# A change to a kernel

A Trainium2 kernel in raw Bass. Each change is traced through the code before it is run; then its result is given, and at the end why.

## The inputs

From the reference program:

~~~python
D_MODEL = 2048
BATCH = 1
SEQ = 256
DEPTH = 2
N_A_LAYERS = DEPTH // 2
N_B_LAYERS = DEPTH - N_A_LAYERS
HEAD_DIM = 128
ROT_DIM = HEAD_DIM // 4
ROPE_THETA = 500000.0
NORM_EPS = 1e-6
NEG_INF = -1e30
A_PATTERNS = ((128, 1), (512, 4), (2048, 16))
N_A_GROUPS = len(A_PATTERNS)
A_HEADS = 8
A_GROUP_WIDTH = A_HEADS * HEAD_DIM
A_QKV_WIDTH = N_A_GROUPS * 3 * A_GROUP_WIDTH
BAND_BLOCK = 128
B_HEADS = 8
B_QK_WIDTH = B_HEADS * 2 * HEAD_DIM
B_V_DIM = 2 * HEAD_DIM
B_V_WIDTH = B_HEADS * B_V_DIM
Q_BLOCK = 128
D_FF = 4 * D_MODEL
N_MOD = 6
kernel_name = "yoco_dilated_diffattn_adaln_trunk"
~~~

The reference program's inputs, by name, type and shape:

~~~text
x: float32 [1, 256, 2048]
c: float32 [1, 2048]
positions: int32 [1, 256]
ada_w: float32 [2, 2048, 12288]
ada_b: float32 [2, 12288]
norm_g: float32 [2, 2, 2048]
a_w_qkv: float32 [1, 2048, 9216]
a_q_gain: float32 [1, 3, 128]
a_k_gain: float32 [1, 3, 128]
a_w_o: float32 [1, 1024, 2048]
kv_ada_w: float32 [2048, 4096]
kv_ada_b: float32 [4096]
kv_norm_g: float32 [2048]
kv_w_k: float32 [2048, 2048]
kv_w_v: float32 [2048, 2048]
kv_k_gain: float32 [2, 128]
b_w_q: float32 [1, 2048, 2048]
b_q_gain: float32 [1, 2, 128]
b_lambda: float32 [1, 4, 128]
b_subln_g: float32 [1, 256]
b_w_o: float32 [1, 2048, 2048]
mlp_w1: float32 [2, 2048, 8192]
mlp_w2: float32 [2, 8192, 2048]
~~~

## The kernel

This version passes the check below. Parts that the changes do not touch are left out, as marked.

~~~python
import math
from contextlib import ExitStack
import numpy as np
import concourse.bass as bass
from concourse import mybir
P = 128
SEQ = 256
T = SEQ // P
D = 2048
KT = D // P
NC = 512
PK = 2
PIECES = KT // PK
SLOTS = 6
ADA_SLOTS = 2
HD = 128
HEADS_A = 8
GROUPS = 3
# ... lines 19 to 26 left out
MAPS = 4
# ... lines 28 to 40 left out
    def up(self, k=1):
        self.n += k
        return self.n
# ... lines 44 to 51 left out
FIRST_PIECES = 4
# ... lines 53 to 57 left out
DRAIN = 2
HOLD = 4
ADA_WO = after((0, 2), (0, 2), (0,), first=1)
# ... lines 61 to 68 left out
def trunk(nc, x_in, vecs_in, pos_in, gain_rot_in, gain_cols_in, subg_in, lamb_in, ada_in, bias_cols_in, bias_rows_in, w_in, out):
    ctx = ExitStack()
    with ctx:
        def sb(name, shape, dt=F32):
            return ctx.enter_context(nc.sbuf_tensor(name, shape, dt))
# ... lines 74 to 87 left out
        hT_hi = sb("hT_hi", [P, KT, T * P], F32R)
        hT_lo = sb("hT_lo", [P, KT, T * P], F32R)
# ... lines 90 to 119 left out
        corr8 = sb("corr8", [P, 8])
        d8 = sb("d8", [P, 8])
        r8 = sb("r8", [P, 8])
        m_old = sb("m_old", [P, 2, 8])
        den = sb("den", [P, 2, 8])
        rden = sb("rden", [P, 16])
# ... lines 126 to 154 left out
        tr = [ctx.enter_context(nc.psum_tensor(f"tr{b}", [P, NC], F32)) for b in range(2)]
        sc = ctx.enter_context(nc.psum_tensor("sc", [P, NC], F32))
        ov = ctx.enter_context(nc.psum_tensor("ov", [P, NC], F32))
        sta = st_a[:, :].rearrange("p (t n) -> p t n", t=T)
        stb = st_b[:, :].rearrange("p (t n) -> p t n", t=T)
        stx = st_x[:, :].rearrange("p (t n) -> p t n", t=T)
# ... lines 161 to 163 left out
        head_out = work[:, :].rearrange("p (h t e) -> p h t e", t=T, e=2 * HD)
# ... lines 165 to 169 left out
        mm_done = sem("mm_done")
# ... lines 171 to 176 left out
        tr_free = [sem(f"tr_free{b}") for b in range(2)]
        vec_full, col_full, row_full = sem("vec_full"), sem("col_full"), sem("row_full")
        hT_full, mid_full, qk_full, pt_full = sem("hT_full"), sem("mid_full"), sem("qk_full"), sem("pt_full")
# ... lines 180 to 183 left out
        ov_full, ov_free = sem("ov_full"), sem("ov_free")
        rms_done, rstd_done, scaled, roped = sem("rms_done"), sem("rstd_done"), sem("scaled"), sem("roped")
        staged, staged_v = sem("staged"), sem("staged_v")
# ... lines 187 to 189 left out
        smx_done, p_done, mix_done = sem("smx_done"), sem("p_done"), sem("mix_done")
        sub_rms, den_inv = sem("sub_rms"), sem("den_inv")
# ... lines 192 to 200 left out
        def _(sp):
# ... lines 202 to 207 left out
            def ada_piece():
                n["ada"].up()
                s = (n["ada"].n - 1) % ADA_SLOTS
                if n["ada"].n == 2 * KT + 1:
                    sp.wait_ge(ada_mm, 2 * KT)
                sp.wait_ge(ada_used, n["ada"].n)
                sp.dma_start(ada_raw[:, s, :], av[n["ada"].n - 1]).then_inc(ada_in[s], 16)
# ... lines 215 to 219 left out
            def chunk(ch, pieces=PIECES, ada=()):
                for j in range(pieces):
                    weight_piece()
                    if (ch, j) in ada:
                        ada_piece()
# ... lines 225 to 278 left out
            rows = out.rearrange("(t p) d -> p t d", p=P)
# ... lines 280 to 287 left out
        def _(pe):
            n = Counts()
            def claim_tr(b):
                n[f"tr{b}"].up()
                pe.wait_ge(tr_free[b], n[f"tr{b}"].n)
            def claim_main(par):
                n[f"ro{par}"].up()
                pe.wait_ge(read_out[par], n[f"ro{par}"].n)
            def gemm(par, pairs, hi, lo, side=None, ready=None):
                claim_main(par)
                for j in range(pairs):
# ... lines 299 to 303 left out
                    for k in range(PK):
                        kt = PK * j + k
# ... lines 306 to 315 left out
            def piece(par, pairs, hi, lo, j, s, tiles):
                for k in range(PK):
                    kt, wc = PK * j + k, cols(k, NC)
# ... lines 319 to 325 left out
            def next_piece():
                n["w"].up()
                pe.wait_ge(lo_done, n["w"].n)
                return (n["w"].n - 1) % SLOTS
            def unit(u):
                b = u % 2
                claim_tr(b)
                ready = (staged_v, staged)[b]
# ... lines 334 to 354 left out
            def gemm_arrive(par):
# ... lines 356 to 366 left out
                for j, s in held:
                    pe.wait_ge(hT_split, made + HOLD + j + 1)
                    piece(par, PIECES, hT_hi, hT_lo, j, s, (1,)).then_inc(mm_done, 1)
                    claim_tr(j % 2)
                    pe.wait_ge(staged, n["staged"].up())
                    pair_transposes(j % 2, lambda k, t: stx[:, j % 2, (t * PK + k) * P:(t * PK + k + 1) * P]
                                    ).then_inc(hT_full, 1)
                for j in range(HOLD, PIECES):
                    s = next_piece()
                    pe.wait_ge(hT_split, made + HOLD + j + 1)
                    piece(par, PIECES, hT_hi, hT_lo, j, s, range(T)).then_inc(mm_done, 1)
            def pair_transposes(b, source):
                for k in range(PK):
                    for t in range(T):
                        at = k * T * P + t * P
                        last = pe.transpose(tr[b][:, at:at + P], source(k, t), ident[:, :])
                return last
            def build(pairs=PIECES, source=None, modulate=True, ahead=4, between=0):
                first, made, made_split = [n["tr0"].n, n["tr1"].n], [0], n["split"].n
                n["split"].up(pairs if modulate else 0)
                def transposes():
# ... lines 388 to 390 left out
                    if source is None:
                        n["staged"].up()
                        pe.wait_ge(staged, n["staged"].n)
# ... lines 394 to 396 left out
                    last.then_inc(hT_full, 1)
                def ready(j):
                    if modulate:
                        pe.wait_ge(hT_split, made_split + j + 1)
                    else:
                        late = between if j >= pairs - 2 else 0
                        pe.wait_ge(tr_free[j % 2], first[j % 2] + j // 2 + 2 + late)
# ... lines 404 to 418 left out
            def sum_rows(quarter):
                def step():
                    if quarter == 0:
                        n["ada"].up(KT)
                        pe.wait_ge(ada_used, n["ada"].n + ADA_SLOTS)
                    claim_tr(quarter % 2)
                    pe.matmul(tr[quarter % 2][:, :], ones[:, :], acc_rows[:, quarter, :], start=True,
                              stop=True).then_inc(row_full, 1)
                return step
# ... lines 428 to 434 left out
            def scores(m, q0=0):
                def step():
                    if m == 0:
                        for b in range(2):
                            pe.wait_ge(tr_free[b], n[f"tr{b}"].n + 1)
                    pe.wait_ge(sc_free, n["sc"].up())
                    q, k = qT[:, q0 + m, :], kT[:, m, :]
                    pe.matmul(sc[:, 0:P], q[:, 0:P], k[:, 0:P], start=True, stop=True)
                    pe.matmul(sc[:, P:3 * P], q[:, P:2 * P], k[:, :], start=True, stop=True).then_inc(sc_full, 1)
                return step
            def p_transposes(i, m, ready, name):
                def step():
                    pe.wait_ge(ready, n[name].up())
                    claim_tr(i)
                    for c in range(3):
                        last = pe.transpose(tr[i][:, c * P:(c + 1) * P], sm[:, m, c * P:(c + 1) * P], ident[:, :])
                    last.then_inc(pt_full, 1)
# ... lines 452 to 457 left out
            def wait_pt(i, later=0):
                pe.wait_ge(tr_free[i], n[f"tr{i}"].n + 1 - later)
            def values_ready(par, back):
                pe.wait_ge(read_out[par], n[f"ro{par}"].n + 1 - back)
            def pv_pair(pair, par, back):
                def step():
                    pe.wait_ge(ov_free, n["ov"].up())
                    values_ready(par, back)
                    for i in range(2):
                        wait_pt(i)
                        last = pv(i, HD, 2 * HD * i, (2 * pair + i) * HD)
                    last.then_inc(ov_full, 1)
                return step
            def pv_head(h, back, later=0):
                def step():
                    pe.wait_ge(ov_free, n["ov"].up())
                    values_ready(1, back)
                    wait_pt(h, later)
                    pv(h, 2 * HD, 0, h * 2 * HD).then_inc(ov_full, 1)
                return step
            def attn_a(par, back):
                pt = [[p_transposes(i, 2 * pair + i, p_done, "p") for i in range(2)] for pair in range(2)]
                return ({m: [scores(m)] for m in range(MAPS)},
                        {0: pt[0], 1: [pv_pair(0, par, back)], 2: pt[1], 3: [pv_pair(1, par, back)]})
# ... lines 482 to 485 left out
            def also(side, *others):
                side = {j: list(steps) for j, steps in side.items()}
                for other in others:
                    for j, steps in other.items():
                        side[j] = side.get(j, []) + list(steps)
                return side
            def halves(sum_of, j):
                return {j: [sum_of(0), sum_of(1)], j + 1: [sum_of(2), sum_of(3)]}
            def all_of(*sides):
                for side in sides:
# ... lines 496 to 501 stand in the diff
            pe.wait_ge(vec_in, 16)
            claim_tr(0)
            pe.transpose(tr[0][:, 0:96], cols_in[0:96, :], ident[0:96, 0:96]).then_inc(vec_full, 1)
            def first_columns(j, a):
                i = FIRST_PIECES * j + a
# ... lines 507 to 509 left out
                for k in range(FIRST_PIECES - PE_TILES[a], FIRST_PIECES):
                    kt = FIRST_PIECES * a + k
# ... lines 512 to 523 left out
            def first_transposes(j):
                claim_tr(0)
                pe.wait_ge(staged, n["staged"].up())
                pair_transposes(0, lambda k, t: stx[:, j % 2, (t * PK + k) * P:(t * PK + k + 1) * P]).then_inc(hT_full, 1)
            def first_piece(j, part):
# ... lines 529 to 546 left out
                last.then_inc(mm_done, 1)
# ... lines 548 to 568 left out
            def group(g, last):
                shift_sums = [{5: [sum_columns(0), sum_columns(1)]}, {0: [sum_columns(2), sum_columns(3)]}]
                scale_sums = [{5: [sum_columns(0, gate), sum_columns(1, gate)]},
                              {0: [sum_columns(2, gate), sum_columns(3, gate)]}]
                if g:
                    gemm(1, *h, side=also(attn_a(1, 1)[1], qk, scale_sums[0] if g == 2 else {}))
                    gemm(0, *h, side=also(scale_sums[1] if g == 2 else {}, qk, shift_sums[0] if g == 1 else {}))
                    gemm(1, *h, side=shift_sums[1] if g == 1 else None)
                else:
# ... lines 578 to 597 stand in the diff
                def block(number, last=False):
                    first = [n["tr0"].n, n["tr1"].n]
                    def hidden(par):
                        def step():
                            pe.wait_ge(read_out[par], n[f"ro{par}"].n + 1)
                            for kp in range(2):
                                claim_tr(kp)
                                pair_transposes(
                                    kp, lambda k, t: stb[:, t, (PK * kp + k) * P:(PK * kp + k + 1) * P]
                                ).then_inc(mid_full, 1)
                        return step
                    def mid_ready(j):
                        late = 2 if number == 0 and j >= 2 * (gate_at + 1) else 0
                        pe.wait_ge(tr_free[j % 2], first[j % 2] + j // 2 + 2 + late)
# ... lines 612 to 627 left out
                    block(number)
                block(3, True)
            mlp(True, 1)
            gemm_arrive(0)
            for ch in range(1, 4):
                gemm(ch % 2, *h, side=qk)
# ... lines 634 to 658 stand in the diff
        def _(act):
            n = Counts()
            def split():
                n["w"].up()
                fills, s = divmod(n["w"].n - 1, SLOTS)
                act.wait_ge(raw_in[s], 16 * (fills + 1))
                act.activation(w_hi[:, s, :], w_raw[:, s, :], ACT.Copy).then_inc(hi_done, 1)
            def chunk(pieces, side=None):
                for j in range(pieces + 1):
                    for step in (side or {}).get(j, ()):
                        step()
                    if j < pieces:
                        split()
            def ended(back):
                act.wait_ge(mm_done, n["w"].n + SLOTS - back)
            def chained(ins):
                ins.then_inc(seq_a, 1)
                act.wait_ge(seq_a, n["seq"].up())
# ... lines 677 to 688 left out
            def qk_scale(par):
                def step():
# ... lines 691 to 699 left out
                    act.sem_inc(read_out[par], 1)
                return step
            def move_tile0(dst, first, kinds=1):
                def step():
                    n["qk"].up(2)
                    act.wait_ge(qk_full, n["qk"].n - 1)
                    source = tr[0][:, :].rearrange("p (m n) -> p m n", m=MAPS)
                    for c in range(kinds):
                        last = act.activation(dst[:, c::kinds, 0:P], source[:, c::kinds, :], ACT.Copy,
                                              scale=gain_cols[:, first + c:first + c + 1])
                    last.then_inc(tr_free[0], 1)
                return step
            def values(par, back=4):
                def step():
                    ended(back)
                    act.activation(vv[:, 0, :], main[par][0][:, :], ACT.Copy)
                    act.activation(vv[:, 1, :], main[par][1][:, :], ACT.Copy).then_inc(read_out[par], 1)
                return step
            def exps(running):
                def step():
# ... lines 720 to 722 left out
                    for m in range(MAPS):
                        act.activation(sm[:, m, 0:P], sm[:, m, 0:P], ACT.Exp, bias=neg8[:, 2 * m:2 * m + 1],
                                       accum_out=d8[:, 2 * m:2 * m + 1])
                        act.activation(sm[:, m, P:3 * P], sm[:, m, P:3 * P], ACT.Exp, bias=neg8[:, 2 * m + 1:2 * m + 2],
                                       accum_out=d8[:, 2 * m + 1:2 * m + 2]).then_inc(p_done, 1)
                return step
            def move_pt():
                n["pt"].up(2)
                act.wait_ge(pt_full, n["pt"].n - 1)
                act.activation(pT[:, 0, :], tr[0][:, 0:3 * P], ACT.Copy).then_inc(tr_free[0], 1)
            def sub_stats():
                act.wait_ge(ov_full, n["ov"].up())
# ... lines 735 to 746 left out
                def step():
                    act.wait_ge(x_done, n["x"].up())
                    squares(c)
                return step
            def root():
                act.wait_ge(x_sum, n["xs"].up())
                act.activation(rmsx[:, :], sumx[:, :], ACT.Sqrt, bias=eps_t[:, :], scale=1.0 / D).then_inc(x_rms, 1)
            def first_values():
# ... lines 755 to 765 stand in the diff
                    if sections:
                        if j == 0 or first:
                            act.wait_ge(mod_done, n["mod"].up())
                        if n["modulated"].n >= 2:
                            act.wait_ge(hT_split, n["modulated"].n - 1)
                        for k in range(PK):
# ... lines 772 to 777 left out
                        source = stb[:, j % 2, :]
# ... lines 779 to 783 left out
            def tile_root(t):
                def step():
                    ready = (x_half, x_done)[t]
                    act.wait_ge(ready, n[("half", "x")[t]].up())
# ... lines 788 to 796 left out
            def high_unit(u, sections):
                t, quad = divmod(u, 2)
                def step():
                    if u == 0:
                        act.wait_ge(mod_done, n["mod"].up())
                    act.wait_ge(hT_full, n["hT"].up())
# ... lines 803 to 852 left out
            def group(g, last):
# ... lines 854 to 857 left out
                else:
                    chunk(PIECES, {3: [qk_stats(1, 5), qk_scale(1)], 5: [move_tile0(q4, g), qk_stats(0, 6)],
                                   6: [qk_scale(0)], 7: [first_values], 8: [move_tile0(k4, GROUPS + g)]})
                chunk(PIECES, {4: [qk_stats(1)], 5: [qk_scale(1)], 8: [move_tile0(q4, g), exps(True)]})
                chunk(PIECES, {4: [qk_stats(0), move_pt], 5: [qk_scale(0)], 6: [move_pt],
                               8: [move_tile0(k4, GROUPS + g)]})
                if not last:
# ... lines 865 to 873 stand in the diff
                chunk(PIECES, arrive([squares_of(2)], sections))
                def block(last=False):
                    def relu(par):
                        def step():
                            ended(4)
                            for t in range(T):
                                last = act.activation(sta[:, t, :], main[par][t][:, :], ACT.Relu)
                            last.then_inc(relu_done, 1)
                        return step
                    def mid(c):
                        def step():
                            for kp in range(2):
                                act.wait_ge(mid_full, n["mid"].up())
                                kt = 4 * c + PK * kp
                                act.activation(mid_hi[:, kt:kt + PK, :],
                                               tr[kp][:, :].rearrange("p (k n) -> p k n", k=PK),
                                               ACT.Copy).then_inc(hi_part, 1)
# ... lines 891 to 910 left out
            side[7].append(qk_scale(1))
            chunk(PIECES, side)
            n["ov"].up(4 * GROUPS)
            chunk(PIECES, {2: [move_tile0(qT[:, 3 * MAPS:4 * MAPS, :], 8, 2)], 4: [qk_stats(0)], 5: [qk_scale(0)],
                           8: [move_tile0(k4, 6, 2)]})
            for u in range(1, 4):
# ... lines 917 to 924 stand in the diff
        @block.vector
        def _(dve):
            n = Counts()
            def chained(ins):
                ins.then_inc(seq_v, 1)
                dve.wait_ge(seq_v, n["seq"].up())
# ... lines 931 to 936 left out
            def ada_piece(kt, total=acc):
# ... lines 938 to 941 left out
                a, piece = n["ada"].n, ada_raw[:, s, :]
                if kt == 0:
                    ins = dve.tensor_scalar(total[:, :], piece, c_act[:, 0:1], None, ALU.mult)
                else:
                    dve.wait_ge(ada_used, a - 1 + ADA_SLOTS)
                    ins = dve.scalar_tensor_tensor(out=total[:, :], in0=piece, scalar=c_act[:, kt:kt + 1],
                                                   in1=total[:, :], op0=ALU.mult, op1=ALU.add)
                ins.then_inc(ada_used, 1)
            def first_ada(j, a):
# ... lines 951 to 955 left out
                for k in range(tiles):
                    piece, c = ada_start[s][:, cols(k, NC)], c_act[:, FIRST_PIECES * a + k:FIRST_PIECES * a + k + 1]
                    if a == 0 and k == 0:
                        ins = dve.tensor_scalar(total, piece, c, None, ALU.mult)
                    else:
                        if k == 0:
                            dve.wait_ge(ada_used, ADA_SLOTS + i)
                        ins = dve.scalar_tensor_tensor(out=total, in0=piece, scalar=c, in1=total,
# ... lines 964 to 967 left out
            def first_modulation(j):
# ... lines 969 to 974 left out
                dve.scalar_tensor_tensor(out=scale, in0=scale, scalar=1.0, in1=vec[:, V_G, at],
                                         op0=ALU.add, op1=ALU.mult).then_inc(mod_done, 1)
# ... lines 977 to 985 left out
            def column_sums(quarter):
                def step():
                    dve.wait_ge(col_full, n["col"].up())
                    dve.tensor_reduce(sums[:, quarter * 4:(quarter + 1) * 4],
                                      tr[quarter % 2][:, :].rearrange("p (k n) -> p k n", k=4),
                                      mybir.AxisListType.X, ALU.add).then_inc(tr_free[quarter % 2], 1)
                return step
            def add_columns(at, signal=None):
                def step():
                    settled()
                    ins = dve.tensor_tensor(modc[:, at, :], modc[:, at, :], sums[:, :], ALU.add)
                    if signal:
                        ins.then_inc(signal, 1)
                return step
            def add_mixed_columns(i):
                def step():
                    settled()
                    dst = modc[:, S_SHIFT_T1:S_SHIFT_T1 + MIXED, cols(i, 4)]
                    dve.tensor_tensor(dst, dst, sums[:, :].rearrange("p (s k) -> p s k", s=MIXED), ALU.add)
                return step
            all_sums = [column_sums(quarter) for quarter in range(4)]
            def move_rows(quarter):
                def step():
                    if quarter == 0:
                        dve.wait_ge(gate_bias, n["gate"].up(16))
                    dve.wait_ge(row_full, n["row"].up())
                    dve.tensor_tensor(gate[:, quarter, :], tr[quarter % 2][:, :], gate[:, quarter, :],
                                      ALU.add).then_inc(tr_free[quarter % 2], 1)
                return step
            all_rows = [move_rows(quarter) for quarter in range(4)]
            def settled():
                chained(dve.memset(scratch[:, :], 0.0))
            def invert_rms():
                dve.wait_ge(rms_done, n["rms"].up())
                dve.reciprocal(rstd[:, :], rms[:, :]).then_inc(rstd_done, 1)
            def rope(first, kinds=1):
                def step():
# ... lines 1023 to 1032 left out
                    dve.tensor_tensor(rotary, rot[:, 0], rot[:, 1], ALU.add).then_inc(roped, 1)
                return step
            def move_tile1(dst, first, kinds=1):
                def step():
                    dve.wait_ge(qk_full, n["qk"].up(2))
                    source = tr[1][:, :].rearrange("p (m n) -> p m n", m=MAPS)
                    for c in range(kinds):
                        last = dve.tensor_scalar(dst[:, c::kinds, P:2 * P], source[:, c::kinds, :],
                                                 gain_cols[:, first + c:first + c + 1], None, ALU.mult)
                    last.then_inc(tr_free[1], 1)
                return step
            def mask_scores(m, mask):
                def step():
                    dve.wait_ge(sc_full, n["sc"].up())
                    dve.memset(scratch[:, :], 0.0)
                    for t, c in ((0, slice(0, P)), (1, slice(P, 3 * P))):
                        last = dve.tensor_tensor_reduce(sm[:, m, c], sc[:, c], mask[:, c], SCALE, NEG, ALU.add,
                                                        ALU.max, m8[:, 2 * m + t:2 * m + t + 1])
                    last.then_inc(sc_free, 1)
                return step
            def running_max(quad):
                def step():
                    dve.wait_ge(sc_free, n["sc"].n + 1)
                    chained(dve.tensor_tensor(mn8[:, :], m8[:, :], m_old[:, quad, :], ALU.max))
                    dve.tensor_scalar(neg8[:, :], mn8[:, :], -1.0, None, ALU.mult)
                    chained(dve.tensor_tensor(diff8[:, :], m_old[:, quad, :], mn8[:, :], ALU.subtract))
                    dve.tensor_copy(m_old[:, quad, :], mn8[:, :]).then_inc(smx_done, 1)
                return step
            def negate_max():
                dve.wait_ge(sc_free, n["sc"].n + 1)
                dve.tensor_scalar(neg8[:, :], m8[:, :], -1.0, None, ALU.mult).then_inc(smx_done, 1)
# ... lines 1064 to 1073 stand in the diff
                        for t in range(T):
                            m = 2 * pair + i
                            o = group_out[:, quad * MAPS + m, t, :]
                            last = dve.scalar_tensor_tensor(
                                out=o, in0=o, scalar=corr8[:, 2 * m + t:2 * m + t + 1],
                                in1=ov[:, (i * T + t) * HD:(i * T + t + 1) * HD], op0=ALU.mult, op1=ALU.add)
                    last.then_inc(ov_free, 1)
                return step
            def mix():
                dve.wait_ge(p_done, n["p"].up(MAPS))
# ... lines 1084 to 1096 left out
            def sub_norm(head):
                def step():
# ... lines 1099 to 1105 left out
                    last.then_inc(ov_free, 1)
# ... lines 1107 to 1111 left out
            def pair(j, first=False):
                def step():
                    dve.wait_ge(hi_part, n["hi"].up())
                    dve.memset(marks[:, j:j + 1], 0.0).then_inc(tr_free[0 if first else j % 2], 1)
                    low(j, stb[:, j % 2, :], hT_split)
                return step
            def entry(before, sections, g):
                def start():
                    settled()
                    scale = modc[:, sections[0], :]
                    dve.scalar_tensor_tensor(out=scale, in0=scale, scalar=1.0, in1=vec[:, V_G + g, :],
                                             op0=ALU.add, op1=ALU.mult).then_inc(mod_done, 1)
# ... lines 1124 to 1128 left out
                def step():
                    dve.wait_ge(hi_part, n["hi"].up())
                    low(j, tr[j % 2][:, :], tr_free[j % 2])
                return step
            def sum_x():
                dve.wait_ge(x_sq, n["sq"].up(4))
                chained(dve.tensor_tensor(pairx[:, :, :], ssx[:, :, 0:2], ssx[:, :, 2:4], ALU.add))
                dve.tensor_tensor(sumx[:, :], pairx[:, :, 0], pairx[:, :, 1], ALU.add).then_inc(x_sum, 1)
            def sum_part():
# ... lines 1138 to 1140 left out
                dve.tensor_scalar(partx[:, :], sumx[:, :], 1.0 / D, EPS, ALU.mult, ALU.add).then_inc(x_sum, 1)
            def tile_recip(t):
                def step():
                    dve.wait_ge(x_rms, n["xr"].up())
                    dve.reciprocal(rstdx[:, t:t + 1], rmsx[:, t:t + 1]).then_inc(x_rstd, 1)
                    dve.wait_ge(x_rstd, n["xr"].n)
                return step
            def stage_unit(u):
                t, quad = divmod(u, 2)
                def step():
                    dve.wait_ge(hT_full, n["hT"].n + u - 1)
                    dve.tensor_scalar(stx[:, u % 2, :], xs[:, t, cols(quad, NC)], rstdx[:, t:t + 1], None,
                                      ALU.mult).then_inc(staged_v, 1)
                return step
            def low_unit(u):
                t, quad = divmod(u, 2)
                def step():
                    for j in (2 * quad, 2 * quad + 1):
                        dve.wait_ge(hi_part, n["hi"].up())
                        if j % 2:
                            dve.memset(marks[:, u:u + 1], 0.0).then_inc(tr_free[u % 2], 1)
# ... lines 1162 to 1166 left out
            def leave(t, back=0):
                def step():
# ... lines 1169 to 1175 left out
                    if t == 1:
                        dve.sem_inc(read_out[1], 1)
                    xc = xs[:, t, cols(3, NC)]
                    dve.tensor_tensor(xc, xc, sta[:, t, :], ALU.add).then_inc((x_half, x_done)[t], 1)
                return step
            def arrive(sections, g):
                def modulation():
                    settled()
                    scale = modc[:, sections[0], :]
                    dve.scalar_tensor_tensor(out=scale, in0=scale, scalar=1.0, in1=vec[:, V_G + g, :],
                                             op0=ALU.add, op1=ALU.mult).then_inc(mod_done, 1)
# ... lines 1187 to 1194 left out
            def x_recip():
                dve.wait_ge(x_rms, n["xr"].up())
                dve.reciprocal(rstdx[:, :], rmsx[:, :]).then_inc(x_rstd, 1)
            def ended(back):
                dve.wait_ge(mm_done, n["w"].n + SLOTS - back)
            def update(c, back=4):
# ... lines 1201 to 1212 left out
            dve.sem_inc(ada_used, ADA_SLOTS)
            for s in (*read_out, *tr_free):
                dve.sem_inc(s, 1)
# ... lines 1216 to 1226 left out
            dve.tensor_scalar(residue[:, :], residue_i[:, :], 0.0, NEG, ALU.is_gt, ALU.mult).then_inc(residue_done, 1)
            dve.wait_ge(vec_full, 1)
            dve.tensor_copy(vec[:, :, :].rearrange("p a b -> p (a b)"), tr[0][:, 0:96]).then_inc(tr_free[0], 1)
            dve.wait_ge(tr_free[0], 2)
            dve.sem_inc(vec_done, 1)
# ... lines 1232 to 1234 left out
            dve.tensor_tensor(c_act[:, :], c_act[:, :], vec[:, V_C, :], ALU.mult).then_inc(c_ready, 1)
# ... lines 1236 to 1275 left out
            dve.sem_inc(tr_free[1], 1)
# ... lines 1277 to 1280 left out
            def invert_den(quad):
                def step():
                    settled()
                    dve.reciprocal(rden[:, quad * 8:(quad + 1) * 8], den[:, quad, :]).then_inc(den_inv, 1)
                return step
            def group(g, last):
                sc4 = [mask_scores(m, masks[:, g, :]) for m in range(MAPS)]
                def qkv_chunk(c, side):
                    chunk((g, c), PIECES, side, ADA_QKV, 0, (acc, gate_flat))
                if g:
                    early = all_sums[0:2] if g == 2 else []
# ... lines 1292 to 1305 left out
                if not last:
                    qkv_chunk(5, {4: [sc4[0]], 5: [sc4[1]], 6: [sc4[2]], 7: [sc4[3]], 8: [running_max(1)]})
            dve.wait_ge(consts, 3)
            dve.wait_ge(gain_in, 16 * 3)
            for g in range(GROUPS - 1):
                group(g, False)
# ... lines 1312 to 1323 stand in the diff
                def square(par):
                    def step():
                        dve.wait_ge(relu_done, n["relu"].up())
                        for t in range(T):
                            last = dve.scalar_tensor_tensor(out=stb[:, t, :], in0=main[par][t][:, :], scalar=0.0,
                                                            in1=sta[:, t, :], op0=ALU.max, op1=ALU.mult)
                        last.then_inc(read_out[par], 1)
                    return step
                def mid(c):
                    def step():
                        for kp in range(2):
                            dve.wait_ge(mid_full, n["mid"].up())
                            dve.wait_ge(hi_part, n["hi"].up())
                            kt = 4 * c + PK * kp
                            dve.tensor_tensor(mid_lo[:, kt:kt + PK, :],
                                              tr[kp][:, :].rearrange("p (k n) -> p k n", k=PK),
                                              mid_hi[:, kt:kt + PK, :].bitcast(F32),
                                              ALU.subtract).then_inc(tr_free[kp], 1)
                    return step
                def block(i, last=False):
                    sides = [{4: [square(1 - c % 2)], 7: [mid(c - 1)]} for c in range(1, 5)]
                    sides += [{4: [update(c)]} for c in range(3)]
                    first = i == 0
# ... lines 1347 to 1361 left out
            causal = [mask_scores(m, masks[:, 3, :]) for m in range(MAPS)]
            kv_ada = [(c - 4, j) for c, j in ADA_Q] + ADA_K + ADA_V
            def section_chunk(ch, side):
                chunk(ch, PIECES, side, kv_ada)
# ... lines 1366 to 1373 left out
            for u in range(1, 4):
                side = {4: [causal[0]], 5: [causal[1]], 6: [causal[2]], 7: [causal[3]], 8: [negate_max]}
                if u == 1:
                    side[6] += all_rows[0:2]
                    side[7] += all_rows[2:4]
                if u == 3:
                    side[6] += all_sums[0:2]
                    side[7] += all_sums[2:4]
                    side[8] += [add_columns(S_SCALE_M1)]
# ... lines 1383 to 1393 stand in the diff
            leave(1)()
        @block.gpsimd
        def _(pool):
            n = Counts()
            def chained(ins):
                ins.then_inc(seq_g, 1)
                pool.wait_ge(seq_g, n["seq"].up())
            def stage(pairs, source):
                for j in pairs:
                    if n["hT"].n > 1:
                        pool.wait_ge(hT_full, n["hT"].n - 1)
                    n["hT"].up()
                    for dst, src, scale in source(j, stx[:, j % 2, :]):
                        last = pool.tensor_scalar(dst, src, scale, 1.0, ALU.mult, ALU.mult)
                    last.then_inc(staged, 1)
# ... lines 1409 to 1411 left out
            def head_rows(j, dst):
# ... lines 1413 to 1432 left out
                                              channel_multiplier=1)
            last = pool.affine_select(out=masks[:, 0, P:2 * P], in_=masks[:, 0, P:2 * P], compare_op=ALU.is_ge,
                                      fill=NEG, base=0, pattern=[[1, P]], channel_multiplier=-1)
            last.then_inc(consts, 1)
            pool.wait_ge(vec_full, 1)
# ... lines 1438 to 1446 stand in the diff
                    pool.wait_ge(x_rstd, updates + t)
                    pool.wait_ge(hT_full, n["hT"].n - 2)
                    pool.tensor_scalar(stx[:, 1, :], xs[:, t, cols(1, NC)], rstdx[:, t:t + 1], 1.0, ALU.mult,
                                       ALU.mult).then_inc(staged, 1)
                stage(range(HOLD, PIECES), x_rows)
# ... lines 1452 to 1456 left out
def kernel(**inputs):
# ... lines 1458 to 1463 left out
    order = [section(*a) for a in ((0, 0), (0, 1), (0, 3), (0, 4), (0, 2), (0, 5), (1, 0), (1, 1), ("kv", 0), ("kv", 1),
                                   (1, 2), (1, 4), (1, 3), (1, 5))]
    ada = [w for w, _ in order]
    ada[6:10] = [np.concatenate([w[:, cols(i, NC)] for w in ada[6:10]], axis=1) for i in range(4)]
    first = [np.concatenate([w[:, cols(j, PK * P)] for w in ada[0:2]], axis=1) for j in range(PIECES)]
    ada[0:2] = [w.reshape(FIRST_PIECES, KT // FIRST_PIECES, P, NC).transpose(0, 2, 1, 3).reshape(-1, D) for w in first]
    bias = [b for _, b in order]
    bias_cols = np.stack([b.reshape(KT, P) for b in (*bias[0:4], *bias[6:10], bias[12], bias[11])])
# ... lines 1472 to 1477 stand in the diff
        for quad in range(2):
# ... lines 1479 to 1491 stand in the diff
    gains = np.concatenate([f["a_q_gain"][0], f["a_k_gain"][0], f["kv_k_gain"], f["b_q_gain"][0]], axis=0)
    arrays = {
        "x": f["x"].reshape(SEQ, D),
        "vecs": vecs,
        "pos": f["positions"].reshape(T, P).T,
        "gain_rot": gains[:, :ROT].reshape(-1),
# ... lines 1498 to 1508 left out
    for name, a in arrays.items():
        args.append(nc.dram_tensor(name, a.shape, mybir.dt.from_np(a.dtype), kind="ExternalInput").ap())
    args.append(nc.dram_tensor("out", (SEQ, D), F32, kind="ExternalOutput").ap())
# ... lines 1512 to 1514 left out
~~~

## The check

Each version is built for the chip and then run in the instruction-level simulator with its race detector on. The run must end, and the outputs must be finite and agree with the reference within bounds. A version can fail by a data race, a semaphore race, a deadlock, NaN or inf, wrong values, a read of memory that it has not written, or a refusal by the build. The simulator fills memory that was never written with NaN and refuses most reads of bytes that still belong to an earlier tile. The race detector takes semaphore waits and drains, with what follows from them, as order. Queue order serves between TensorE's matmuls and transposes, except in the row-tile case below; on another engine it does not order a compute instruction's write after an earlier compute instruction's read, whatever the distance. It also counts as data races, when nothing orders them, two engines on one PSUM bank and 32-partition quadrant, reads included; two matmuls from different row tiles of one tiling mode into one bank and quadrant; and two Pool instructions in which different Q7 cores both read or both write the same 16 partitions, the cores being counted from each operand's start partition. A wait on an engine's compute instruction covers its earlier compute instructions. Most reads of SBUF or PSUM bytes last written under another tensor's name are refused, padding included.

## Change 1, to the kernel above

~~~diff
--- before.py
+++ after.py
@@ -496,6 +496,29 @@
                     for j in sorted(side):
                         for step in side[j]:
                             step()
+            head_claim = {}
+            def head_transposes(j, source=None):
+                def step():
+                    claim_tr(j % 2)
+                    head_claim[j] = n[f"tr{j % 2}"].n
+                    if source is None:
+                        pe.wait_ge(staged, n["staged"].up())
+                        last = pair_transposes(j % 2, lambda k, t: stx[:, j % 2, (t * PK + k) * P:(t * PK + k + 1) * P])
+                    else:
+                        last = pair_transposes(j % 2, lambda k, t: source(PK * j + k, t))
+                    last.then_inc(hT_full, 1)
+                return step
+            def first_two(pairs, early, side):
+                order = [(c, j) for js in (range(early), range(early, pairs)) for c in range(2) for j in js]
+                for i, (c, j) in enumerate(order):
+                    if j == 0:
+                        claim_main(c)
+                    s = next_piece()
+                    if c == 0:
+                        pe.wait_ge(tr_free[j % 2], head_claim[j] + 1)
+                    piece(c, pairs, hT_hi, hT_lo, j, s, range(T)).then_inc(mm_done, 1)
+                    for step in side.get(i, ()):
+                        step()
             qk = {3: [qk_transposes]}
             pe.sem_inc(mm_done, SLOTS)
             pe.wait_ge(consts, 2)
@@ -578,20 +601,22 @@
                     gemm(1, *h, side={1: [qk_transposes], 5: [qk_transposes]})
                 scores_, values_ = attn_a(0, 1)
                 gemm(0, *h, side=also(scores_, qk))
-                early = {5 + m: attn_a(1, 0)[0][m] for m in range(3)} if last else {}
+                early = {}
+                if last:
+                    ahead = attn_a(1, 0)[0]
+                    early = {5: [*ahead[0], sum_rows(0), sum_rows(1)],
+                             6: [*ahead[1], head_transposes(0), head_transposes(1)],
+                             7: [*ahead[2], sum_rows(2), sum_rows(3)]}
                 gemm(1, *h, side=also(values_, qk, early))
                 if not last:
                     gemm(0, *h, side=attn_a(1, 1)[0])
             for g in range(GROUPS):
                 group(g, g == GROUPS - 1)
-            scores_, values_ = attn_a(1, 0)
+            scores_, values_ = attn_a(1, 1)
             scores_[3][0]()
-            side, ready = build(PIECES // 2, modulate=False, ahead=2, between=4)
-            attention = [step for j in range(4) for step in values_[j]]
-            for ch in range(3):
-                gemm(ch % 2, PIECES // 2, hT_hi, hT_lo, ready=ready if ch == 0 else None,
-                     side={0: [sum_rows(quarter) for quarter in range(4)], 1: attention + side[0] + side[1]}
-                     if ch == 0 else None)
+            first_two(PIECES // 2, 2, {1: values_[0], 2: values_[1] + values_[2],
+                                       3: [head_transposes(2), *values_[3]], 4: [head_transposes(3)]})
+            gemm(0, PIECES // 2, hT_hi, hT_lo)
             gemm_leave(1, PIECES // 2, hT_hi, hT_lo)
             def mlp(sums, gate_at):
                 gemm_arrive(0)
@@ -634,25 +659,29 @@
             side, ready = build()
             gemm(0, *h, side=also(side, {5: [qk_transposes]}), ready=ready)
             gemm(1, *h, side=qk)
+            def heads(kt, t):
+                return head_out[:, kt // 2, t, (kt % 2) * P:(kt % 2 + 1) * P]
             for u in range(1, 4):
                 scores_, values_ = attn_b((u - 1) * MAPS, 1)
                 sums = {1: halves(sum_rows, 1), 3: halves(sum_columns, 1)}.get(u, {})
                 gemm(0, *h, side=also(scores_, sums))
                 last_unit = attn_b(3 * MAPS, 0)
-                early = {5: last_unit[0][0], 6: last_unit[0][1], 7: last_unit[0][2]} if u == 3 else {}
+                early = {5: last_unit[0][0], 6: [*last_unit[0][1], head_transposes(0, heads), head_transposes(1, heads)],
+                         7: last_unit[0][2]} if u == 3 else {}
                 gemm(1, *h, side=also(values_, qk, early))
-            pe.wait_ge(ov_free, n["ov"].n + 1)
+            def head_done(j):
+                def step():
+                    pe.wait_ge(ov_free, n["ov"].n + j - 6)
+                    head_transposes(j, heads)()
+                return step
             scores_, values_ = last_unit
             scores_[3][0]()
-            side, ready = build(source=lambda kt, t: head_out[:, kt // 2, t, (kt % 2) * P:(kt % 2 + 1) * P],
-                                modulate=False, between=1)
-            def last_pair():
-                pe.wait_ge(ov_free, n["ov"].n + 1)
-                side[3][0]()
-            gemm(0, *h, side={0: side[0], 1: side[1], 3: values_[1], 4: values_[2], 5: values_[4] + side[2],
-                              6: [last_pair]}, ready=ready)
-            for ch in range(1, 3):
-                gemm(ch % 2, *h)
+            pe.wait_ge(ov_free, n["ov"].n + 1)
+            first_two(PIECES, 6, {0: [head_transposes(2, heads), head_transposes(3, heads)],
+                                  1: [head_transposes(4, heads), head_transposes(5, heads)],
+                                  4: values_[1], 5: [pv_head(0, 0)], 6: [pv_head(1, 1)],
+                                  8: [head_done(6)], 9: [head_done(7)]})
+            gemm(0, *h)
             gemm_leave(1, *h, side=halves(sum_columns, 0))
             mlp(False, 3)
         @block.scalar
@@ -755,11 +784,11 @@
                 ended(7)
                 act.activation(vv[:, 0, :], sc[:, :], ACT.Copy).then_inc(sc_free, 1)
                 act.activation(vv[:, 1, :], ov[:, :], ACT.Copy).then_inc(ov_free, 1)
-            def high(j, sections, first=False):
+            def high(j, sections, first=False, back=4):
                 bank = tr[0 if first else j % 2]
                 def step():
                     if j == 0 and not first:
-                        ended(4)
+                        ended(back)
                     n["hT"].up()
                     act.wait_ge(hT_full, n["hT"].n)
                     source = bank[:, :]
@@ -865,9 +894,9 @@
                     chunk(PIECES, {4: [values(1)], 8: [exps(True)]})
             for g in range(GROUPS):
                 group(g, g == GROUPS - 1)
-            heads = [high(j, None) for j in range(PIECES)]
-            chunk(PIECES // 2, {4: [*heads[0:2], values(1), exps(True), move_pt, move_pt, *heads[2:4]]})
-            chunk(PIECES // 2)
+            heads = [high(j, None, back=SLOTS) for j in range(PIECES)]
+            chunk(PIECES // 2, {3: heads[0:2], 4: [values(1), exps(True), move_pt]})
+            chunk(PIECES // 2, {2: [move_pt], 4: heads[2:4]})
             for c in range(2):
                 chunk(PIECES // 2, {4: [squares_of(c)]})
             def mlp(final, sections):
@@ -917,8 +946,8 @@
                 chunk(PIECES, {4: [values(1)], 8: [exps(False)]})
                 chunk(PIECES, {4: [qk_stats(0), move_pt], 5: [qk_scale(0)], 6: [sub_stats],
                                8: [move_tile0(k4, 6, 2), sub_stats]})
-            chunk(PIECES, {4: [*heads[0:4], values(1), exps(False)], 5: [heads[4]], 6: [heads[5]], 8: [move_pt]})
-            chunk(PIECES, {1: [sub_stats], 2: [heads[6], sub_stats], 3: [heads[7]]})
+            chunk(PIECES, {3: heads[0:2], 4: [values(1), exps(False)], 5: heads[2:4], 6: heads[4:6], 8: [move_pt]})
+            chunk(PIECES, {1: [sub_stats], 2: [sub_stats], 4: [heads[6]], 5: [heads[7]]})
             for c in range(2):
                 chunk(PIECES, {4: [squares_of(c)]})
             mlp(True, (S_SCALE_M1, S_SHIFT_M1))
@@ -1064,10 +1093,17 @@
             def move_pt():
                 dve.wait_ge(pt_full, n["pt"].up(2))
                 dve.tensor_copy(pT[:, 1, :], tr[1][:, 0:3 * P]).then_inc(tr_free[1], 1)
-            def merge(quad, pair):
+            def den_update():
+                chained(dve.tensor_tensor(den[:, 1, :], den[:, 1, :], corr8[:, :], ALU.mult))
+                chained(dve.tensor_tensor(den[:, 1, :], den[:, 1, :], d8[:, :], ALU.add))
+                dve.reciprocal(rden[:, 8:16], den[:, 1, :])
+            def merged():
+                settled()
+                dve.sem_inc(den_inv, 1)
+            def merge(quad, pair, den_too=True):
                 def step():
                     dve.wait_ge(ov_full, n["ov"].up())
-                    if pair == 1:
+                    if pair == 1 and den_too:
                         chained(dve.tensor_tensor(den[:, quad, :], den[:, quad, :], corr8[:, :], ALU.mult))
                         dve.tensor_tensor(den[:, quad, :], den[:, quad, :], d8[:, :], ALU.add)
                     for i in range(2):
@@ -1312,12 +1348,14 @@
             group(GROUPS - 1, True)
             sc4 = [mask_scores(m, masks[:, GROUPS - 1, :]) for m in range(MAPS)]
             lows = [low_of_heads(j) for j in range(PIECES)]
-            chunk(0, PIECES // 2, {1: [sc4[0]], 2: [sc4[1]], 3: [sc4[2]],
-                                   4: [sc4[3], running_max(1), *lows[0:2], *all_rows, lambda: ada_piece(0), move_pt,
-                                       merge(1, 0), move_pt, merge(1, 1), invert_den(1), lambda: ada_piece(1),
-                                       *lows[2:4]]})
-            for c in range(1, 4):
-                chunk(c, PIECES // 2, {4: [update(c - 1)]}, ADA_WO, DRAIN)
+            def all_exps():
+                dve.wait_ge(p_done, 2 * MAPS * GROUPS)
+            chunk(0, PIECES // 2, {1: [sc4[0], *all_rows[0:2]], 2: [sc4[1]], 3: [sc4[2], *lows[0:2], *all_rows[2:4]],
+                                   4: [sc4[3], running_max(1), lambda: ada_piece(0), all_exps, den_update, move_pt]})
+            chunk(1, PIECES // 2, {0: [lambda: ada_piece(1)], 2: [move_pt, merge(1, 0, False), merged],
+                                   3: [merge(1, 1, False), merged], 4: lows[2:4]}, ADA_WO, DRAIN)
+            chunk(2, PIECES // 2, {2: [update(0)], 4: [update(1)]}, ADA_WO, DRAIN)
+            chunk(3, PIECES // 2, {4: [update(2)]}, ADA_WO, DRAIN)
             def mlp(sections, g, ada, first_ada, kt0, gate_at):
                 chunk(0, PIECES, arrive(sections, g), ADA_ENTRY, kt0)
                 kt0 += len(ADA_ENTRY)
@@ -1383,11 +1421,10 @@
                 section_chunk(2 * u, side)
                 section_chunk(2 * u + 1, {2: [mix], 4: [move_pt, invert_rms], 5: [rope(6, 2)],
                                           6: [sub_norm(2 * u - 2)], 8: [move_tile1(k4, 6, 2), sub_norm(2 * u - 1)]})
-            section_chunk(8, {1: [causal[0]], 2: [causal[1]], 3: [causal[2]],
-                              4: [causal[3], negate_max, *lows[0:4]], 5: [lows[4]], 6: [lows[5], mix], 8: [move_pt]})
-            section_chunk(9, {1: [sub_norm(6)], 2: [lows[6], sub_norm(7)], 3: [lows[7]],
-                              4: [update(0)]})
-            section_chunk(10, {4: [update(1)]})
+            section_chunk(8, {1: [causal[0]], 2: [causal[1]], 3: [causal[2], *lows[0:2]],
+                              4: [causal[3], negate_max], 5: [*lows[2:4]], 6: [*lows[4:6], mix], 8: [move_pt]})
+            section_chunk(9, {1: [sub_norm(6)], 2: [sub_norm(7)], 4: [lows[6]], 5: [lows[7]]})
+            section_chunk(10, {2: [update(0)], 4: [update(1)]})
             section_chunk(11, {4: [update(2)], 5: all_sums[0:2], 6: [*all_sums[2:4], add_columns(S_SHIFT_M1)]})
             mlp((S_SCALE_M1, S_SHIFT_M1), 3, (), ADA_GATE_B, 0, 4)
             leave(0)()
@@ -1438,9 +1475,9 @@
             pool.wait_ge(trig_done, 1)
             pool.wait_ge(x_rstd, 1)
             stage(range(PIECES), x_rows)
-            for quad in range(2):
-                pool.wait_ge(den_inv, quad + 1)
-                stage(range(2 * quad, 2 * quad + 2), head_rows)
+            for ready, js in ((1, (0, 1)), (2, (2,)), (3, (3,))):
+                pool.wait_ge(den_inv, ready)
+                stage(js, head_rows)
             def arrive(updates):
                 for t in range(T):
                     n["hT"].up(2)
@@ -1472,6 +1509,10 @@
     def pieces(w):
         k, m = w.shape
         return w.reshape(k // (PK * P), PK, P, m // NC, NC).transpose(3, 0, 2, 1, 4).reshape(-1, PK * NC)
+    def first_two(rows, early):
+        w = rows.reshape(4, -1, P, PK * NC)
+        two = [w[c, js] for js in (slice(0, early), slice(early, None)) for c in range(2)]
+        return np.concatenate([*two, *w[2:4]]).reshape(-1, PK * NC)
     qkv = f["a_w_qkv"][0].reshape(D, GROUPS, 3, 2, NC)
     stream = []
     for g in range(GROUPS):
@@ -1479,13 +1520,13 @@
             for part in range(3):
                 stream.append(pieces(qkv[:, g, part, quad]))
     stream[0:3] = [np.stack([w.reshape(PIECES, P, PK * NC) for w in stream[0:3]], axis=1).reshape(-1, PK * NC)]
-    stream.append(pieces(f["a_w_o"][0]))
+    stream.append(first_two(pieces(f["a_w_o"][0]), 2))
     for layer in range(LAYERS):
         if layer:
             stream.append(pieces(f["b_w_q"][0]))
             for u in range(4):
                 stream += [pieces(f["kv_w_k"][:, cols(u, NC)]), pieces(f["kv_w_v"][:, cols(u, NC)])]
-            stream.append(pieces(f["b_w_o"][0]))
+            stream.append(first_two(pieces(f["b_w_o"][0]), 6))
         for b in range(4):
             stream += [pieces(f["mlp_w1"][layer][:, cols(b, D)]), pieces(f["mlp_w2"][layer][cols(b, D)])]
     vecs = np.concatenate([f["c"].reshape(-1, P), f["norm_g"].reshape(-1, P), f["kv_norm_g"].reshape(-1, P)])
~~~

### Trace

1. Hunks, in order.
 - PE helpers: new `head_transposes` (claims tr0/tr1, waits `staged`, increments `hT_full`) and `first_two` (interleaves pieces of chunks 0 and 1).
 - PE `group`/output projection a: `sum_rows` and heads 0, 1 move into the last qkv gemm; `first_two(4, 2, ...)` replaces the first two gemms.
 - PE projection b: `first_two(8, 6, ...)`, `head_done`.
 - ACT: `high` gets `back`; the `heads` and `move_pt` steps move.
 - DVE: `den_update`, `merged`, `merge(..., den_too)`; `lows`, `all_rows`, `update` move.
 - Pool: `den_inv` thresholds 1, 2, 3.
 - Host: weight rows reordered by `first_two`.

2. Host order against PE order. With pairs=4, early=2, PE's `order` is (0,0),(0,1),(1,0),(1,1),(0,2),(0,3),(1,2),(1,3). The host concatenates w[0,0:2], w[1,0:2], w[0,2:4], w[1,2:4], then w[2:4]. `pieces` puts the column chunk outermost, then the piece, so `reshape(4, -1, P, PK * NC)` is right and all concatenated parts are 3-D. For 8 and 6 the same holds. The two orders agree.

3. Does ACT's early `high(0)` overwrite hT that the last qkv gemm still reads? With `back=SLOTS` at step 3, n["w"] is base+3, so the wait is mm_done >= base+3+6-6 = base+3. mm_done starts at 6 (`pe.sem_inc(mm_done, SLOTS)`), so base-3 pieces are done, that is, pieces 0 to 4 of the last gemm (kt 0 to 9). Heads 0 and 1 write kt 0 to 3, and `heads[2:4]` write kt 4 to 7, all inside kt 0 to 9. In projection b, `heads[4:6]` write up to kt 11, but `values(1)` at step 4 has already run `ended(4)`, which covers the whole gemm. The tensors are safe on that account.

4. `update(0)` at chunk 2, step 2: n["w"] = base+8+2, so `ended(4)` asks for base+6 pieces. Chunk 0 ends with (0,3), the sixth piece. Projection b: 16+2-4 = 14, and (0,7) is the fourteenth. Both counts are exact, if DVE's left-out `chunk` numbers steps as ACT's does.

5. `den_inv`: `invert_den(0)` (its call is in left-out lines) gives 1; `merged` after `merge(1, 0, False)` gives 2, and after `merge(1, 1, False)` gives 3. Pool stages j=2 (kt 4, 5) at 2 and j=3 (kt 6, 7) at 3. Pair 0 of quad 1 is heads 4 and 5, so j=2 matches. `settled()` waits on seq_v, and a wait on a compute instruction covers its engine's earlier compute instructions, so rden and group_out are complete.

6. The tr claims that the change adds in the last qkv gemm. tr0 is claimed by sum_rows(0), head 0, sum_rows(2). DVE frees them in that order: `all_rows[0:2]` at step 1, `lows[0:2]` then `all_rows[2:4]` at step 3. The DVE splits needed to reach step 3 are of projection pieces 0 to 2, whose slots were used by the last gemm's pieces 2 to 4; these are finished by side step 5. The exact ADA_QKV placement, on which `sum_rows(0)`'s `ada_used` wait depends, is left out. No cycle shows here.

7. The projection a sides. `first_two` gets `{1: values_[0], 2: values_[1] + values_[2], 3: [head_transposes(2), *values_[3]], 4: [head_transposes(3)]}`.
 - i=1: both pair 0 transposes claim tr0 and tr1.
 - i=2: piece (1,0) claims main 1 first, so `values_ready(1, 1)` asks for n+1-1, the release by `values(1)`. Then pv_pair(0) waits for both pt moves, and the pair 1 transposes claim tr0 and tr1. ACT frees tr0 by `move_pt` at its chunk 1 step 2, DVE frees tr1 at its chunk 1 step 2.
 - i=3: head_transposes(2) claims tr0. Call the new count v; `claim_tr` waits tr_free[0] >= v, met by ACT's pair 1 move. `staged` for j=2 needs den_inv 2, which DVE gives after merge(1,0), fed by pv_pair(0). So PE issues head 2's transposes.

8. Can pv_pair(1), next in the same step, proceed? Its first wait for i=0 is `wait_pt(0)`: `pe.wait_ge(tr_free[i], n[f"tr{i}"].n + 1 - later)` with later=0. n["tr0"] is now v, raised by head_transposes(2), so the wait is tr_free[0] >= v+1. The pair 1 pT move only brought it to v. The missing increment is the release of head 2.

9. Who releases head 2? `low_of_heads(2)`, ending in `low(j, tr[j % 2][:, :], tr_free[j % 2])`. DVE runs it as `4: lows[2:4]` of chunk 1, after `3: [merge(1, 1, False), merged]`. That merge opens with `dve.wait_ge(ov_full, n["ov"].up())`. merge(1,0) has taken pv_pair(0)'s increment, so this one needs pv_pair(1)'s.

10. Is there another way round? pv_pair(1) puts its `ov_full` increment on its last matmul, behind the blocked wait. ACT's `heads[2:4]` at chunk 1 step 4 only increments `hi_part`. ACT has no further move_pt in projection a: its two are at chunk 0 step 4 and chunk 1 step 2, both spent on pairs 0 and 1. DVE cannot pass its wait to reach step 4. So PE waits for tr_free[0] from lows[2], lows[2] sits behind merge(1,1), and merge(1,1) waits on PE. The removed form ran all of `attention` before `side[0] + side[1]`, so its wait_pt saw only the pt claims.

11. Counting tr_free[0] from a base of v-5 before sum_rows(0) claims: sum 0 claims v-5, head 0 v-4, sum 2 v-3, pt pair 0 v-2, pt pair 1 v-1, head 2 v. Releases bring it to v-4, v-3, v-2, v-1 and v after the first five. v+1 comes only from head 2. The cycle stands.

12. Projection b, briefly. pv_head(0, 0) at i=5 precedes claim_main(1) at i=6, and pv_head(1, 1) follows it, so those back values fit. Heads 6 and 7 come at i=8 and i=9, after both pv_heads, so the same trap is not there. Its left-out `attn_b` is not needed.

13. Weighing. Weight order, hT overwrites, updates and denominators hold as far as printed. The fault is step 8's circular wait, which is independent of timing: every schedule reaches i=3 of projection a and stops. No earlier race was found in the printed lines. Forecast: the run ends in a deadlock between PE and DVE over tr_free[0] and ov_full.

Verdict before the run: it deadlocks (chance of passing: 4 in 100).

### Result

The version deadlocked.

~~~text
DeadlockException: Deadlock detected!
simulate(): machine quiescent with 39 timeline(s) still parked — deadlock:
  core 0 I-15347: parked on SemWait { wait: SyncWait { sync_type: semaphore, id: 127, ant_name: Some("hT_full"), wait_mode: sem_ge_imm, wait_value: Some(12), wait_reg: None }, receive_overhead_ns: 8 }
  core 0 I-18724: parked on SemWait { wait: SyncWait { sync_type: semaphore, id: 136, ant_name: Some("ov_full"), wait_mode: sem_ge_imm, wait_value: Some(12), wait_reg: None }, receive_overhead_ns: 7 }
[cut]
~~~

## Trying a fix

Step 8 names the fault. `ov_full` at 12 is DVE's `merge(1, 1, False)`, the last of 12 merges; `hT_full` at 12 is ACT's high for head 3, after 8 and three heads. `pv_pair(1)` must be issued before `head_transposes(2)` raises its `wait_pt` target.

~~~diff
--- before.py
+++ after.py
@@ -616,5 +616,5 @@
             scores_[3][0]()
             first_two(PIECES // 2, 2, {1: values_[0], 2: values_[1] + values_[2],
-                                       3: [head_transposes(2), *values_[3]], 4: [head_transposes(3)]})
+                                       3: [*values_[3], head_transposes(2)], 4: [head_transposes(3)]})
             gemm(0, PIECES // 2, hT_hi, hT_lo)
             gemm_leave(1, PIECES // 2, hT_hi, hT_lo)
~~~

`wait_pt` now counts only the pair 1 pT moves, so `pv_pair(1)` can feed `merge(1, 1, False)` and `lows[2:4]` follow. Head 2 still needs only `den_inv` 2, and head 3 follows the second `merged`. Projection b places heads 6 and 7 after both `pv_head` calls. The main risk is a count or race past the old stop, above all in left-out DVE chunk placement and projection b. Chance of passing: 80 in 100.

The patched version passed the check.

The pass confirms that the cycle is gone and that nothing it hid fails the check; the patched version was not run on a chip. The swap cures the fault. `wait_pt` still counts every claim of its bank, not only those of the pT moves; what changed is that the latest claim is now the pair 1 transposes'. The printed part of the message does not show PE's wait on `tr_free[0]`; that side of the cycle rests on the code and on the pass. It gives up issuing head 2's transposes ahead of `pv_pair` for pair 1. Another place was `wait_pt` with `later` 1 for tr0 alone. Assigning `hT_full` 12 to ACT rests partly on left-out lines. Hunks were not tested singly.

## Why change 1 failed

The rule comes from the code: with `later` 0, as here, `wait_pt` asks for one more than the current claim count of its tr bank, so it waits for the release of the latest claim, whoever made it. The earlier kernel ran all of `attention` before `side[0] + side[1]`, so there the latest claims were those of the p transposes. A chip would hang too, since the wait cannot be satisfied, a cause that the Trainium skill's hang page names; not run there.

The trace in hindsight. Steps 7 to 10 reached the real cause, and step 11's counts from v-5 to v recount correctly. One wording is loose. Step 10: "saw only the pt claims" holds of the latest claims, which decide the wait; the tr count also held earlier claims of the same banks. Step 9's tie of the quoted `low` call to `low_of_heads`, and step 10's remark that ACT's heads only raise `hi_part`, rest on partly left-out lines; the parked waits agree with both. Step 6 left the ADA_QKV placement open; the run got past it. The pass of the patched version, in the simulator only, bears out steps 2, 4, 5 and 12, whose host order, counts and projection b sides it keeps.

To carry over. When steps that claim a shared PSUM bank are reordered, check each wait computed from the current claim count: a claim slipped in before it can make it await that new claim's release, which may depend on the waiter.
